# A change to a kernel

A Trainium2 kernel in raw Bass. Each change is traced through the code before it is run; then its result is given, and at the end why.

## The inputs

From the reference program:

~~~python
D_MODEL = 1024
BATCH = 1
SEQ = 256
DEPTH = 2
HEAD_DIM = 64
ROT_DIM = HEAD_DIM // 4
ROPE_THETA = 500000.0
NORM_EPS = 1e-6
Q_BLOCK = 128
D_FF = 2816
NEG_INF = -1e30
A_GROUPS = 4
A_CHUNK = 128
A_WIDTH = A_GROUPS * HEAD_DIM
B_HEADS = 12
B_KV_HEADS = 3
B_WIDTH = B_HEADS * HEAD_DIM
B_KV_WIDTH = B_KV_HEADS * HEAD_DIM
CMP_LEN = 32
CMP_STRIDE = 16
CMP_HIDDEN = 256
SLC_BLOCK = 64
SLC_TOPN = 8
WINDOW = 512
N_BRANCH = 3
FORCE_SCORE = 1e4
C_HEADS = 8
C_WIDTH = C_HEADS * HEAD_DIM
IDX_HEADS = 4
IDX_DIM = 32
IDX_ROT = IDX_DIM // 4
DSA_TOPK = 256
D_HEADS = 8
D_WIDTH = D_HEADS * HEAD_DIM
MOBA_BLOCK = 256
MOBA_TOPK = 3
EVEN_SPLITS = (2 * A_WIDTH, B_WIDTH) + (B_KV_WIDTH,) * 6 + (B_HEADS * N_BRANCH,)
ODD_SPLITS = (C_WIDTH, HEAD_DIM, HEAD_DIM, IDX_HEADS * IDX_DIM, IDX_DIM, IDX_HEADS, D_WIDTH, D_WIDTH, D_WIDTH)
EVEN_IN = sum(EVEN_SPLITS)
ODD_IN = sum(ODD_SPLITS)
MIX_OUT = A_WIDTH + B_WIDTH
N_EVEN = (DEPTH + 1) // 2
N_ODD = DEPTH // 2
RWKV_HEADS = 8
def setup_inputs(seed=0):
    out = dict(first_inputs(seed))
    for name, value in second_inputs(seed + 1).items():
        if name != "x":
            out[name + "_2"] = value
    return out
def setup_inputs(seed=0):
    import zlib
    import numpy as np
    out = dict(_drawn_inputs(seed))
    spreads = {}
    factors = {'rwkv_ln_g_2': 4.416,
     'rwkv_ln_b_2': 2.934,
     'vres_b_2': 81.53,
     'mla_q_norm_g_2': 8.0,
     'mla_kv_norm_g_2': 5.687,
     'mla_qk_norm_q_2': 8.0,
     'mla_qk_norm_k_2': 8.0,
     'gdn_norm_g_2': 3.225,
     'vres_mu_2': 8.0,
     'vres_down_2': 4.417,
     'vres_up_2': 4.374,
     'ple_norm_g_2': 2.668}
    for name, (base, spread) in spreads.items():
        noise = np.random.default_rng([zlib.crc32(name.encode()), seed]).standard_normal(out[name].shape)
        drawn = base * np.exp(spread * noise) if base else spread * noise
        out[name] = jnp.asarray(drawn.astype(out[name].dtype))
    for name, factor in factors.items():
        out[name] = (out[name] * factor).astype(out[name].dtype)
    return out
~~~

## The kernel

This version passes the check below. Parts that the changes do not touch are left out, as marked.

~~~python
from collections import namedtuple
from contextlib import ExitStack
import numpy as np
import concourse.bass as bass
from concourse import mybir
F32 = mybir.dt.float32
BF16 = mybir.dt.bfloat16
I32 = mybir.dt.int32
U32 = mybir.dt.uint32
ALU = mybir.AluOpType
ACT = mybir.ActivationFunctionType
AX = mybir.AxisListType.X
P = 128
S = 256
TB = S // P
D = 1024
KT = D // P
HD = 64
BANK = 512
GROUP = 256
A_WIDTH = 256
SEVEN_SPARE = 3 * 4 * BANK + 4 * BANK
UNIT = KT * GROUP
RING = 9 * UNIT
# ... lines 25 to 29 left out
FF_PAIRS = 11
def constant_table():
    r = np.arange(P)
    row, col = r[:, None], r[None, :]
# ... lines 34 to 63 left out
    where, at = {}, 0
# ... lines 65 to 68 left out
    return np.ascontiguousarray(np.concatenate(list(parts.values()), axis=1)), where
# ... lines 70 to 86 left out
    where, at = {}, 0
# ... lines 88 to 90 left out
    return np.ascontiguousarray(np.concatenate([np.asarray(a) for a in parts.values()], axis=1)), where
# ... lines 92 to 97 left out
    where, at = {}, 0
# ... lines 99 to 101 left out
    return np.ascontiguousarray(np.concatenate([np.asarray(a).ravel() for a in parts.values()])[None]), where
# ... lines 103 to 106 left out
    out, at = [], 0
# ... lines 108 to 119 left out
EVEN_CHUNKS = [512] * 4 + [420]
ODD_CHUNKS = [292] + [512] * 4
# ... lines 122 to 124 left out
RWKV_IN, MLA_IN, GDN_QKV = 1792, 416, 1536
def even_columns():
# ... lines 127 to 133 stand in the diff
def odd_columns():
    qc, kc, vc, qi, ki, wi, qd, kd, vd = (np.arange(n) + at for at, n in zip(
        (0, 512, 576, 640, 768, 800, 804, 1316, 1828), (512, 64, 64, 128, 32, 4, 512, 512, 512)))
    return np.concatenate([qi, ki, wi, kc, vc, qd, kd, qc, vd])
def merge_chunks(w_gate, branches, w_out):
    gates = [(0, 256), (D, 256), (256, 256), (D + 256, 256), (2 * D, 512), (512, 256), (768, 256), (D + 512, 512), (2 * D + 512, 512)]
# ... lines 140 to 142 left out
    return np.concatenate([np.ascontiguousarray(w).ravel() for w in out])
NE, QUAD, BLOCK, ROUNDS, GROUPS = 8, 4, 32, 3, 14
# ... lines 145 to 158 left out
    for at, (group, kind, i) in enumerate(mixture_units()):
# ... lines 160 to 170 left out
        for half in range(2):
# ... lines 172 to 216 left out
class Program:
    def __init__(self, nc, inp, tables):
# ... lines 219 to 222 left out
        self.before = None
        sb = lambda name, n: self.ctx.enter_context(nc.sbuf_tensor(name, [P, n], F32))
        self.ring = sb("ring", RING)
# ... lines 226 to 232 left out
        self.mean, self.rstd, self.warm = stats[:, 4:6], stats[:, 6:8], stats[:, 8:9]
# ... lines 234 to 240 left out
        self.psum = self.ctx.enter_context(nc.psum_tensor("psum", [P, 8, BANK], F32))
        self.x = self.x_sb[:].rearrange("p (b d) -> p b d", b=TB)
        self.xT = self.xT_sb[:].rearrange("p (k t) -> p k t", k=KT)
# ... lines 244 to 249 left out
        at, n = self.const_at[name]
        return self.consts[:, at:at + n]
    def col(self, name):
        at, n = self.col_at[name]
        return self.cols[:, at:at + n]
# ... lines 255 to 261 left out
        at, n = self.row_at[name]
# ... lines 263 to 268 left out
    def solo(self, engine, steps, loads=()):
# ... lines 270 to 276 left out
    def __init__(self, prog):
        self.prog = prog
# ... lines 279 to 287 left out
        self.block = self.block_ctx.__enter__()
        return self
    def semaphore(self, name):
        s = self.ctx.enter_context(self.prog.nc.semaphore(f"{name}_{self.number}"))
        self.sems.append(s)
        return s
# ... lines 294 to 297 left out
        self.prog.before = self
class Steps:
    def __init__(self, eng, sem):
        self.eng, self.sem, self.n = eng, sem, 0
# ... lines 302 to 306 left out
class Arena:
    def __init__(self, prog, at=0):
        self.prog, self.at = prog, at
    def take(self, *shape, align=1):
        n = int(np.prod(shape))
        assert self.at + n <= self.prog.arena_size, ("arena", self.at, n, self.prog.arena_size)
        v = self.prog.arena[:, self.at:self.at + n]
        self.at += n
        if len(shape) == 1:
            return v
        names = "abcd"[:len(shape)]
        kw = {names[i]: shape[i] for i in range(len(shape) - 1)}
        return v.rearrange(f"p ({' '.join(names)}) -> p {' '.join(names)}", **kw)
# ... lines 320 to 322 left out
    def __init__(self, prog, pieces):
        self.prog, self.pieces = prog, pieces
        self.arrived = {}
    def buffer(self, i):
        src, at = self.pieces[i]
        return self.prog.ring[:, at:at + src.shape[1]] if isinstance(at, int) else at
# ... lines 329 to 337 left out
    def wait(self, eng, i):
        eng.wait_ge(*self.arrived[i])
    def missing(self):
        return [i for i in range(len(self.pieces)) if i not in self.arrived]
def chunk_weights(prog, flat, widths, places, kt=KT):
    pieces, at = [], 0
# ... lines 344 to 347 left out
FFN_LAYOUTS = {
# ... lines 349 to 353 left out
    slots, sums = FFN_LAYOUTS[layout]
# ... lines 355 to 359 left out
    w.slots, w.sums, w.down = slots, sums, total + 1
    return w
def transposes(prog, sources, dst, width=P, gains=None):
    n = len(sources)
    banks = [(b, min(4, n - 4 * b)) for b in range(-(-n // 4))]
    with prog.phase() as ph:
        bank_full, emptied = ph.semaphore("bank_full"), [ph.semaphore("emptied_by_scalar"), ph.semaphore("emptied_by_vector")]
# ... lines 367 to 395 left out
    def __init__(self, prog, ph, xn, gain, scaled=True, rows=None, rstd=None):
        self.prog, self.xn, self.gain, self.scaled = prog, xn, gain, scaled
        self.rows, self.rstd = (prog.x, prog.rstd) if rows is None else (rows, rstd)
        self.piece_scaled, self.turned = ph.semaphore("piece_scaled"), ph.semaphore("turned")
        self.turned_by = [ph.semaphore("xT_by_scalar"), ph.semaphore("xT_by_vector")]
    def on_tensor(self, pe):
        prog = self.prog
        src = self.xn if self.scaled else prog.x
        for j in range(4):
            for b in range(TB):
                if self.scaled:
                    pe.wait_ge(self.piece_scaled, TB * j + b + 1)
                for i in range(2):
                    k = 2 * j + i
                    last = pe.transpose(prog.psum[:, 4 + j, i * S + b * P:i * S + (b + 1) * P],
                                        src[:, b, k * P:(k + 1) * P], prog.ident)
            last.then_inc(self.turned, 1)
# ... lines 413 to 416 left out
        prog = self.prog
# ... lines 418 to 431 left out
        prog = self.prog
# ... lines 433 to 439 left out
    def __init__(self, prog, ph, junk, order=None):
        self.prog, self.junk = prog, junk
        self.order = order or [(b, n) for b in range(TB) for n in range(2)]
        self.added, self.squared = ph.semaphore("added"), ph.semaphore("squared")
        self.mean_ready, self.rooted, self.rstd_ready = (ph.semaphore(n) for n in ("mean_ready", "rooted", "rstd_ready"))
    def on_scalar(self, act):
        prog = self.prog
# ... lines 447 to 456 left out
        prog = self.prog
# ... lines 458 to 463 left out
    def __init__(self, prog, ph, junk, order, gain, rows):
        self.prog, self.junk, self.order, self.gain, self.rows = prog, junk, order, gain, rows
        self.added, self.squared = ph.semaphore("added"), ph.semaphore("squared")
        self.gained, self.gained_squared = ph.semaphore("gained"), ph.semaphore("gained_squared")
        self.means_ready, self.rooted, self.rstds_ready = (ph.semaphore(n) for n in ("means_ready", "rooted", "rstds_ready"))
    def on_scalar(self, act):
        prog = self.prog
# ... lines 471 to 490 left out
        prog = self.prog
        first, both = prog.two_means[:, 0:2], prog.two_means[:, 2:4]
# ... lines 493 to 506 left out
        last = pe.transpose(prog.psum[:, bank, k * P:(k + 1) * P], prog.x[:, b, n * BANK + k * P:n * BANK + (k + 1) * P], prog.ident)
# ... lines 508 to 513 left out
    def __init__(self, prog, ph, junk, gain, banks, norm=True):
        self.prog, self.junk, self.gain, self.banks, self.norm = prog, junk, gain, banks, norm
        self.added, self.squared = ph.semaphore("added"), ph.semaphore("squared")
        self.turned, self.copied = ph.semaphore("first_rows_turned"), ph.semaphore("first_rows_copied")
    def on_tensor(self, pe, i):
        pe.wait_ge(self.added, i + 1)
        turn_block(self.prog, pe, FIRST_ROWS[i], self.banks[i]).then_inc(self.turned, 1)
    def on_scalar(self, act):
        prog = self.prog
# ... lines 523 to 534 left out
    def __init__(self, prog, ph, junk, gain, banks, blocks=LAST_ROWS, norm=True):
        self.prog, self.junk, self.gain, self.banks, self.blocks, self.norm = prog, junk, gain, banks, blocks, norm
        self.turned, self.copied = ph.semaphore("rows_turned"), ph.semaphore("rows_copied")
        self.squared, self.mean_ready, self.rooted, self.ready = (
            ph.semaphore(n) for n in ("entry_squared", "entry_mean_ready", "entry_rooted", "entry_rstd_ready"))
    def on_tensor(self, pe):
        for block, bank in zip(self.blocks, self.banks):
            turn_block(self.prog, pe, block, bank).then_inc(self.turned, 1)
    def wait_block(self, pe, block):
        if block in self.blocks:
            pe.wait_ge(self.copied, self.blocks.index(block) + 1)
    def on_vector(self, dve):
        for i, ((b, n), bank) in enumerate(zip(self.blocks, self.banks)):
# ... lines 548 to 554 left out
        for i, block in enumerate(self.blocks):
# ... lines 556 to 561 left out
        prog = self.prog
# ... lines 563 to 567 left out
def stay_busy(prog, pe, bank, n):
    zeros = prog.const("zero").bitcast(BF16)[:, 0:P]
    for _ in range(n):
        pe.matmul(prog.psum[:, bank, :], zeros, spread(zeros.unsqueeze(1), 4, P), start=True, stop=True)
PRODUCTS = ("P1", "P6", "P5", "P7", "P2", "P4", "P3")
FIRST_PRODUCTS = ("P1", "P2", "P5", "P6", "P7", "P4", "P3")
# ... lines 574 to 580 left out
def feed_forward(prog, weights, gain, factor=1.0, after=(), side=None, loads=None, meanwhile=None, fresh=False, exit_gain=None, then="rows", last_norm=None):
    total, psum, ring = FF_PAIRS, prog.psum, prog.ring
    mem = Arena(prog)
    base = mem.take(4096)
    entry_junk = base[:, 0:2 * BANK].rearrange("p (i n) -> p i n", i=2)
# ... lines 586 to 590 left out
    u2, v, first_gate, gate1, p1 = (mem.take(GROUP) for _ in range(5))
# ... lines 592 to 597 left out
        at = weights.slots[c % 3]
# ... lines 599 to 611 left out
        blocks = {"11": hT[:, g, 0, :], "12": hT[:, g, 1, :], "21": hT[:, g, 2, :], "22": hT[:, g, 3, :]}
# ... lines 613 to 617 left out
    made_at = lambda c, name: 7 * c + order_of(c).index(name) + 1
    posted_at = lambda c, name: 7 * c + POSTED[name]
    with prog.phase() as ph:
        made, turned, acc_made, pair_used = (ph.semaphore(n) for n in ("made", "blocks_turned", "acc_made", "pair_used"))
        x_mixed_done, summed, posted, first_posted = (
            ph.semaphore(n) for n in ("x_mixed", "weights_summed", "posted", "first_gate"))
        mixed, down_summed, settled = (ph.semaphore(n) for n in ("hidden_mixed", "down_summed", "settled"))
        silu_ready, copied, p1_copied = (ph.semaphore(n) for n in ("silu_ready", "hidden_copied", "p1_copied"))
        entry = Entry(prog, ph, entry_junk, gain, (6, 7, 3, 4), FIRST_ROWS + LAST_ROWS if fresh else LAST_ROWS)
# ... lines 627 to 804 left out
            def sums_behind(c, i):
                if c < total - 1:
                    sum_up(c + 1, i)
                else:
                    sum_down(0, i)
# ... lines 810 to 842 left out
                dve.tensor_tensor(u2, p1, bank("P6"), ALU.add).then_inc(posted, 1)
# ... lines 844 to 846 left out
                dve.tensor_tensor(v, bank("P7"), u2, ALU.add).then_inc(posted, 1)
                dve.wait_ge(posted, posted_at(c, "v"))
                dve.tensor_tensor(up[:, 1, :], bank("P5"), v, ALU.add).then_inc(posted, 1)
            def finish(c):
                dve.wait_ge(made, made_at(c, "P4"))
                dve.tensor_tensor(gate1, v, bank("P4"), ALU.subtract).then_inc(posted, 1)
# ... lines 853 to 942 left out
BLOCK_PRODUCTS = ("P1", "P2", "P5", "P6", "P3", "P7", "P4")
BLOCK_FACTORS = {"P1": ("11", "11"), "P2": ("12", "21"), "P3": ("S4", "22"), "P4": ("22", "T4"),
                 "P5": ("S1", "T1"), "P6": ("S2", "T2"), "P7": ("S3", "T3")}
class SevenProducts:
    def __init__(self, prog, ph, weights, lhsT, banks, mem, order=BLOCK_PRODUCTS):
        self.prog, self.weights, self.banks, self.order = prog, weights, banks, order
        low, high, half = slice(0, KT // 2), slice(KT // 2, KT), KT // 2
# ... lines 950 to 956 left out
        self.mixed, self.summed, self.made = (ph.semaphore(n) for n in ("rows_mixed", "weights_summed", "blocks_made"))
    def bank(self, name):
        return self.prog.psum[:, self.banks[name], :]
    def wait_made(self, eng, name):
        eng.wait_ge(self.made, self.order.index(name) + 1)
    def mix_on_vector(self, dve, i):
        out, a, b, op = (("S1", "21", "22", ALU.add), ("S2", "S1", "11", ALU.subtract),
                         ("S4", "12", "S2", ALU.subtract), ("S3", "11", "21", ALU.subtract))[i]
        if i in (1, 2):
            dve.wait_ge(self.mixed, i)
        dve.tensor_tensor(self.a[out], self.a[a], self.a[b], op).then_inc(self.mixed, 1)
    def sum_on_vector(self, dve, i):
        out, a, b = (("T1", "12", "11"), ("T2", "22", "T1"), ("T3", "22", "12"), ("T4", "T2", "21"))[i]
        if i == 0:
            self.weights.wait(dve, 0)
            self.weights.wait(dve, 1)
        elif i in (1, 3):
            dve.wait_ge(self.summed, i)
        dve.tensor_tensor(self.w[out], self.w[a], self.w[b], ALU.subtract).then_inc(self.summed, 1)
    def on_tensor(self, pe, name, wait_rows=None, fresh=True):
        left, right = BLOCK_FACTORS[name]
        if left[0] == "S":
            pe.wait_ge(self.mixed, {"S1": 1, "S2": 2, "S4": 3, "S3": 4}[left])
        if right[0] == "T":
            pe.wait_ge(self.summed, int(right[1]))
        else:
            self.weights.wait(pe, int(right[1]) - 1)
        for k in range(KT // 2):
            if wait_rows:
                wait_rows(k)
# ... lines 987 to 992 stand in the diff
        p1_copied, settled = ph.semaphore("p1_copied"), ph.semaphore("settled")
        seven = SevenProducts(prog, ph, weights, lhsT, {"P1": 0, "P2": 1, "P5": 2, "P6": 3, "P3": 4, "P7": 6, "P4": 7}, spare)
        tail = Exit(prog, ph, junk, gain, (5, 0))
        @ph.block.tensor
        def _(pe):
            for name in BLOCK_PRODUCTS:
                seven.on_tensor(pe, name)
                if name == "P6":
                    tail.on_tensor(pe, 0)
                elif name == "P7":
                    pe.wait_ge(p1_copied, 1)
                    tail.on_tensor(pe, 1)
        @ph.block.scalar
        def _(act):
            seven.wait_made(act, "P1")
            act.activation(p1, seven.bank("P1"), ACT.Copy).then_inc(p1_copied, 1)
            tail.on_scalar(act)
        @ph.block.vector
        def _(dve):
# ... lines 1012 to 1022 left out
            dve.wait_ge(p1_copied, 1)
            add(0, 0, p1).then_inc(settled, 1)
            seven.wait_made(dve, "P2")
            dve.wait_ge(settled, 1)
            add(0, 0, seven.bank("P2")).then_inc(tail.added, 1)
            seven.wait_made(dve, "P5")
            add(0, 1, seven.bank("P5")).then_inc(settled, 1)
            add(1, 1, seven.bank("P5")).then_inc(settled, 1)
# ... lines 1031 to 1046 left out
class Group:
    def __init__(self, jobs, places, opens, hide=None, mask=None, gate=None, out=()):
        self.jobs, self.places, self.opens, self.hide, self.mask, self.gate, self.out = jobs, places, opens, hide, mask, gate, out
        self.half = len(jobs[0])
        self.count = 2 * self.half
        self.n = jobs[0][0][1].shape[1]
        self.keys, self.blocks = min(self.n, P), -(-self.n // P)
        self.banks = {bank for bank, at in places}
class OutputTurn:
    def __init__(self, source, dst):
        self.source, self.dst = source, dst
def attention(prog, groups, mem, plain=None):
# ... lines 1059 to 1061 left out
    least, sums = mem.take(4, 16), mem.take(4, 16)
# ... lines 1063 to 1072 left out
    with prog.phase() as ph:
# ... lines 1074 to 1077 left out
        plain_turned, plain_copied = ph.semaphore("plain_turned"), ph.semaphore("plain_copied")
        @ph.block.tensor
        def _(pe):
            def score(i, g):
# ... lines 1082 to 1087 left out
                for j in range(g.half):
                    for x in range(2):
                        qT, kT, _ = g.jobs[x][j]
                        last = pe.matmul(psum[:, 2 * (i % 2) + x, j * g.n:(j + 1) * g.n], qT, kT, start=g.mask is None, stop=True,
                                         skip_group_check=g.mask is not None)
# ... lines 1093 to 1225 left out
def causal_groups(prog, heads, mask, out):
    groups = []
    pairs = len(heads[0])
# ... lines 1229 to 1237 left out
class RopeTables:
    def __init__(self, prog):
        self.prog = prog
        n1, n2 = prog.const_at["freq"][1], prog.const_at["freq2"][1]
        self.n1, self.n = n1, n1 + n2
        prog.cos = prog.rope[:, 0:TB * self.n].rearrange("p (b f) -> p b f", b=TB)
        prog.sin = prog.rope[:, TB * self.n:2 * TB * self.n].rearrange("p (b f) -> p b f", b=TB)
# ... lines 1245 to 1247 left out
    def begin(self, ph):
        self.step, self.wrapped_angles, self.tables = ph.semaphore("rope_step"), ph.semaphore("wrapped_angles"), ph.semaphore("rope_tables")
# ... lines 1250 to 1288 left out
def rotate_to(do, prog, v, to, first, half, work, done, count):
# ... lines 1290 to 1302 left out
def heads_of(z, at, n, width=HD):
    return z[:, :, at:at + n * width].rearrange("p b (h d) -> p b h d", h=n)
def twice(do, dst, src):
    do(do.eng.tensor_copy(dst[:, :, :, 0, :], src), do.eng.tensor_copy(dst[:, :, :, 1, :], src))
def even_mixer(prog, w_in, w_out, w_next, exit_gain):
    NH, NG = 12, 3
    PAIRS6 = NH // 2
    NC = 15
    KC, VC, Q5, A, KS, Q0, VS, VW, GL = 0, 256, 512, 640, 1152, 1536, 2176, 2368, 2560
    KPOS, FIRST = 1152, 6
    mem = Arena(prog)
# ... lines 1314 to 1316 left out
    rot = mem.take(TB, 18 * HD)
    work = mem.take(2 * TB * 8 * 8)
# ... lines 1319 to 1345 stand in the diff
        padded, summed, sums_copied, sums_turned, hid, made, copied = (
            ph.semaphore(n) for n in ("padded", "summed", "sums_copied", "sums_turned", "hidden_done", "made", "copied"))
# ... lines 1348 to 1384 stand in the diff
                    for b in range(TB):
                        last = pe.transpose(psum[:, bank, i * S + b * P:i * S + (b + 1) * P], source(b), prog.ident)
                last.then_inc(turned, 1)
            def turn_sums():
                pe.wait_ge(sums_copied, 1)
                for t in range(2):
                    last = pe.transpose(psum[:, 5, t * P:(t + 1) * P], sums[:, t * P:(t + 1) * P], prog.ident)
                last.then_inc(sums_turned, 1)
            entry.on_tensor(pe)
# ... lines 1394 to 1401 stand in the diff
            chunk(2)
            prog.wait_load(pe, "cmp_w1", "cmp_w2")
# ... lines 1404 to 1410 left out
            last.then_inc(summed, 1)
# ... lines 1412 to 1415 left out
            last.then_inc(made, 1)
# ... lines 1417 to 1420 left out
            last.then_inc(made, 1)
            pe.wait_ge(masked, 1)
            pe.wait_ge(scaled, TB)
            for b in range(TB):
# ... lines 1425 to 1427 left out
                last.then_inc(mixed, 1)
            pe.wait_ge(rotated, 2)
            pe.wait_ge(unturned, 2)
            for i in range(2):
                pe.wait_ge(copied, i + 1)
                turn(4 + i, [lambda b, t=t: rot[:, b, 3 * i * HD + t * HD:3 * i * HD + t * HD + P] for t in range(2)])
            for i, p in enumerate((5, 0)):
                pe.wait_ge(gated_out, 4 * (i + 1))
                turn(6 + i, (lambda b: raw_pair(b, p), lambda b: rot_pair(b, p)))
# ... lines 1437 to 1443 stand in the diff
                turn(4 + (p - 1), (lambda b: raw_pair(b, p), lambda b: rot_pair(b, p)))
            stay_busy(prog, pe, 2, 5)
        def fill_to(f):
            if f < 3:
                return kcvcT[:, 2 * f:2 * f + 2, :].rearrange("p i t -> p (i t)")
            if f < 5:
                return kT[:, 2 * (f - 3):2 * (f - 3) + 2, :].rearrange("p i t -> p (i t)")
            return qT[:, (5, 0, 1, 2, 3, 4)[f - 5]].rearrange("p i t -> p (i t)")
        fill_bank = lambda f: 4 + f if f < 3 else 4 + (f - 3) % 4
        @ph.block.scalar
        def _(act):
            def fill(f):
# ... lines 1456 to 1495 stand in the diff
        def gather(eng, x, done):
            name = ("cmp_pos_k", "cmp_pos_v")[x]
            n = 0
            for par in range(2):
                half = slice(par * HD, (par + 1) * HD)
                for first, count, g in ((0, 3, 0),) if par == 0 else ((0, 2, 1), (2, 1, 0)):
                    t = kcvcT[half, 3 * x + first:3 * x + first + count, :].rearrange("p g (n m) -> p g n m", m=16)
# ... lines 1503 to 1512 left out
        def _(dve):
            do = Steps(dve, step)
            def fill(f):
                dve.wait_ge(turned, f + 1)
                if f >= 5:
# ... lines 1518 to 1557 stand in the diff
            dve.tensor_copy(v_cmp[0:NC], psum[0:NC, 5, 0:NG * HD].rearrange("p (g d) -> p g d", g=NG)).then_inc(copied, 1)
            for b in range(TB):
                dve.wait_ge(mixed, b + 1)
                for g in range(4):
                    c = slice(g * HD, (g + 1) * HD)
                    dve.scalar_tensor_tensor(o[:, b, c], psum[:, 6 + b, c], prog.col("sgu_b")[:, g:g + 1],
# ... lines 1564 to 1571 stand in the diff
            for b in range(TB):
                cg = gates[:, b, :].rearrange("p (h n) -> p h n", n=3)[:, :, 0]
                do(dve.tensor_scalar(cg, cg, prog.const("cmp_any")[:, b:b + 1], None, ALU.mult))
        @ph.block.gpsimd
        def _(pool):
            plain = lambda v, at, n: v[:, :, at:at + n * HD].rearrange("p b (h d) -> p b h d", h=n)[:, :, :, 16:HD]
# ... lines 1578 to 1597 stand in the diff
    groups = []
    turned_o = Arena(prog, max(mem.at, o_end + SEVEN_SPARE))
    oT = turned_o.take(KT, S)
    gate_of = lambda b: gates[:, b, :].rearrange("p (x h n) -> p x n h", x=2, n=3)
    place = lambda p: (6 + p // 4, p % 4 * P)
    for b in range(TB):
        rows, n = slice(b * P, (b + 1) * P), (b + 1) * P
# ... lines 1605 to 1626 left out
def odd_mixer(prog, w_in, w_out, w_next, exit_gain):
    NH, NI, ID, TOP = 8, 4, 32, 64
    QI, KI, WI, KC, VC, QD, KD, QC, VD = (0, 128, 160, 164, 228, 292, 804, 1316, 1828)
# ... lines 1630 to 1632 left out
    work = mem.take(2 * TB * NH * 8)
# ... lines 1634 to 1636 left out
    xn_at = mem.at
# ... lines 1638 to 1642 left out
    xn = Arena(prog, xn_at).take(TB, D)
# ... lines 1644 to 1647 left out
    proj = lambda c, tb: psum[:, (2 * c + tb) % 4, 0:ODD_CHUNKS[c]]
    with prog.phase() as ph:
        bank_full, z_ready, z_vector = ph.semaphore("bank_full"), ph.semaphore("z_by_scalar"), ph.semaphore("z_by_vector")
        rotated, doubled, turned = ph.semaphore("rotated"), ph.semaphore("doubled"), ph.semaphore("tiles_turned")
        turned_by = [ph.semaphore("copied_by_scalar"), ph.semaphore("copied_by_vector")]
        logits, rectified, step = ph.semaphore("logits"), ph.semaphore("rectified"), ph.semaphore("vector_step")
        entry = Entry(prog, ph, xn.rearrange("p b (i n) -> p (b i) n", i=2)[:, 0:2], prog.col("mix_norm1"), (6, 7))
# ... lines 1655 to 3109 left out
    def __init__(self, prog):
        self.prog, self.at = prog, 0
    def take(self, *shape):
        n = int(np.prod(shape))
        assert self.at + n <= RING, ("ring", self.at, n)
        v = self.prog.ring[:, self.at:self.at + n]
        self.at += n
        if len(shape) == 1:
            return v
        names = "abcd"[:len(shape)]
        kw = {names[i]: shape[i] for i in range(len(shape) - 1)}
        return v.rearrange(f"p ({' '.join(names)}) -> p {' '.join(names)}", **kw)
# ... lines 3122 to 3502 left out
    def __init__(self, prog, stream, gain, side):
        self.prog, self.stream, self.gain, self.side = prog, stream, gain, side
        self.mem = Arena(prog)
        self.router = self.mem.take(KT, NE)
# ... lines 3507 to 3509 left out
    def buffer(self, c):
        return self.prog.ring[:, SLOT_AT[2 * c]:SLOT_AT[2 * c] + 2 * UNIT]
    def wait(self, eng, c):
        pass
# ... lines 3514 to 3946 left out
    def __init__(self, prog, layer):
        self.prog, self.layer, self.loaded = prog, layer, False
# ... lines 3949 to 3964 left out
    def on_tensor(self, pe, b, bank):
        if b == 0:
            self.prog.wait_load(pe, f"pT{self.layer}", f"ple_proj{self.layer}")
        else:
            pe.wait_ge(self.taken, 2 * b)
        for n in range(2):
            for i in range(2):
                last = pe.matmul(self.prog.psum[:, bank + n, :], self.pT[:, i, b * P:(b + 1) * P],
                                 self.proj[:, i, n * BANK:(n + 1) * BANK], start=(i == 0), stop=(i == 1))
        last.then_inc(self.made, 1)
# ... lines 3975 to 4186 left out
~~~

## The check

Each version is built for the chip and then run in the instruction-level simulator with its race detector on. The run must end, and the outputs must be finite and agree with the reference within bounds. A version can fail by a data race, a semaphore race, a deadlock, NaN or inf, wrong values, a read of memory that it has not written, or a refusal by the build. The simulator fills memory that was never written with NaN and refuses most reads of bytes that still belong to an earlier tile.

## Change 1, to the kernel above

~~~diff
--- before.py
+++ after.py
@@ -127,7 +127,7 @@
     a, q, kc, vc, ks, vs, kw, vw, gl = (np.arange(n) + at for at, n in zip(
         (0, 512, 1280, 1472, 1664, 1856, 2048, 2240, 2432), (512, 768, 192, 192, 192, 192, 192, 192, 36)))
     pairs = q.reshape(2, 6, HD).transpose(1, 0, 2).reshape(6, P)
-    return np.concatenate([kc, vc, pairs[5], a, ks, kw, pairs[:5].ravel(), vs, vw, gl])
+    return np.concatenate([kc, pairs[5][:HD], vc, pairs[5][HD:], a, ks, kw, pairs[:5].ravel(), vs, vw, gl])
 def even_rows():
     heads = np.arange(A_WIDTH, D).reshape(2, 6, HD).transpose(1, 0, 2)
     return np.concatenate([np.arange(A_WIDTH), heads.ravel()])
@@ -987,6 +987,124 @@
             last = pe.matmul(self.bank(name), self.a[left][:, k, :], self.w[right][:, k, :], start=(fresh and k == 0), stop=(k == KT // 2 - 1),
                              skip_group_check=not fresh)
         last.then_inc(self.made, 1)
+CHUNK_BANK = {"P1": 0, "P2": 0, "P6": 1, "P5": 2, "P3": 2, "P7": 3, "P4": 1}
+CHUNK_POSTED = (None, "u2", "v", "c22", "c21", "c12")
+class BlockedChunks:
+    def __init__(self, prog, ph, weights, widths, z, bases, sums, mixes, temps):
+        self.prog, self.weights, self.widths, self.z, self.bases, self.sums, self.temps = prog, weights, widths, z, bases, sums, temps
+        low, high = slice(0, KT // 2), slice(KT // 2, KT)
+        self.x = {"11": prog.xT[:, low, 0:P], "12": prog.xT[:, high, 0:P], "21": prog.xT[:, low, P:S], "22": prog.xT[:, high, P:S]}
+        self.x.update({f"S{i + 1}": mixes[:, i] for i in range(4)})
+        self.made, self.mixed, self.summed, self.p1_copied, self.posted, self.settled = (ph.semaphore(n) for n in (
+            "blocks_made", "rows_mixed", "weights_summed", "p1_copied", "blocks_posted", "chunks_settled"))
+    def order(self, c):
+        return PRODUCTS if c else FIRST_PRODUCTS
+    def made_at(self, c, name):
+        return 7 * c + self.order(c).index(name) + 1
+    def posted_at(self, c, name):
+        return 1 if name == "c11" else 5 * c + 1 + CHUNK_POSTED.index(name)
+    def half(self, c):
+        return self.widths[c] // 2
+    def bank(self, c, name):
+        n, h = CHUNK_BANK[name], self.half(c)
+        if c == 0 and name == "P2":
+            n = 4
+        return self.prog.psum[:, n, 0:h]
+    def block(self, c, b, n):
+        at = self.bases[c] + n * self.half(c)
+        return self.z[:, b, at:at + self.half(c)]
+    def factor(self, c, name):
+        h = self.half(c)
+        if name in ("T1", "T2", "T4"):
+            return self.sums[("T1", "T2", "T4").index(name)][:, :, 0:h]
+        w = self.weights.buffer(c).rearrange("p (k n) -> p k n", k=KT)
+        i, j = {"11": (0, 0), "12": (0, 1), "21": (1, 0), "22": (1, 1), "T3": (0, 1)}[name]
+        return w[:, i * KT // 2:(i + 1) * KT // 2, j * h:(j + 1) * h]
+    def on_tensor(self, pe, c, name):
+        left, right = BLOCK_FACTORS[name]
+        if name == "P1":
+            self.weights.wait(pe, c)
+            if c == 1:
+                pe.wait_ge(self.posted, self.posted_at(0, "u2"))
+            if c:
+                pe.wait_ge(self.settled, 4 * (c - 1) + 2)
+        elif name == "P6" and c:
+            pe.wait_ge(self.posted, self.posted_at(c - 1, "c21"))
+        elif name == "P5" and c:
+            pe.wait_ge(self.posted, self.posted_at(c - 1, "c12"))
+        elif name == "P7" and c:
+            pe.wait_ge(self.posted, self.posted_at(c - 1, "v"))
+        elif name == "P4":
+            pe.wait_ge(self.posted, self.posted_at(c, "u2"))
+        elif name == "P2" and c:
+            pe.wait_ge(self.p1_copied, c + 1)
+        elif name == "P3":
+            pe.wait_ge(self.posted, self.posted_at(c, "c22"))
+        if left[0] == "S":
+            pe.wait_ge(self.mixed, {"S1": 1, "S2": 2, "S3": 3, "S4": 4}[left])
+        if right[0] == "T":
+            pe.wait_ge(self.summed, 4 * c + int(right[1]))
+        fresh = name != "P3" and not (name == "P2" and c)
+        a, w = self.x[left], self.factor(c, right)
+        for k in range(KT // 2):
+            last = pe.matmul(self.bank(c, name), a[:, k, :], w[:, k, :], start=(fresh and k == 0), stop=(k == KT // 2 - 1),
+                             skip_group_check=True)
+        last.then_inc(self.made, 1)
+    def copy_p1(self, act, c):
+        act.wait_ge(self.made, self.made_at(c, "P1"))
+        if c:
+            act.wait_ge(self.posted, self.posted_at(c - 1, "u2"))
+        act.activation(self.temps(c)[0][:, 0:self.half(c)], self.bank(c, "P1"), ACT.Copy).then_inc(self.p1_copied, 1)
+    def settle(self, act, c, name, func=ACT.Copy):
+        b, n = {"c22": (1, 1), "c11": (0, 0), "c21": (1, 0), "c12": (0, 1)}[name]
+        to = of = self.block(c, b, n)
+        if name == "c11" and c:
+            act.wait_ge(self.made, self.made_at(c, "P2"))
+            of = self.bank(c, "P1")
+        else:
+            act.wait_ge(self.posted, self.posted_at(c, name))
+        act.activation(to, of, func, scale=self.prog.rstd[:, b:b + 1]).then_inc(self.settled, 1)
+    def mix_on_vector(self, dve, i):
+        out, a, b, op = (("S1", "21", "22", ALU.add), ("S2", "S1", "11", ALU.subtract),
+                         ("S3", "11", "21", ALU.subtract), ("S4", "12", "S2", ALU.subtract))[i]
+        if i in (1, 3):
+            dve.wait_ge(self.mixed, i)
+        dve.tensor_tensor(self.x[out], self.x[a], self.x[b], op).then_inc(self.mixed, 1)
+    def sum_on_vector(self, dve, c, i):
+        out, a, b = (("T1", "12", "11"), ("T2", "22", "T1"), ("T3", "22", "12"), ("T4", "T2", "21"))[i]
+        if i == 0:
+            self.weights.wait(dve, c)
+        elif i in (1, 3):
+            dve.wait_ge(self.summed, 4 * c + i)
+        if c and i != 2:
+            dve.wait_ge(self.made, self.made_at(c - 1, ("P5", "P6", None, "P4")[i]))
+        dve.tensor_tensor(self.factor(c, out), self.factor(c, a), self.factor(c, b), ALU.subtract).then_inc(self.summed, 1)
+    def post(self, dve, c, name):
+        h = self.half(c)
+        p1, u2, v = (t[:, 0:h] for t in self.temps(c))
+        if name == "u2":
+            dve.wait_ge(self.made, self.made_at(c, "P6"))
+            dve.wait_ge(self.p1_copied, c + 1)
+            last = dve.tensor_tensor(u2, p1, self.bank(c, "P6"), ALU.add)
+        elif name == "v":
+            dve.wait_ge(self.made, self.made_at(c, "P7"))
+            dve.wait_ge(self.posted, self.posted_at(c, "u2"))
+            last = dve.tensor_tensor(v, self.bank(c, "P7"), u2, ALU.add)
+        elif name == "c22":
+            dve.wait_ge(self.made, self.made_at(c, "P5"))
+            dve.wait_ge(self.posted, self.posted_at(c, "v"))
+            last = dve.tensor_tensor(self.block(c, 1, 1), self.bank(c, "P5"), v, ALU.add)
+        elif name == "c11":
+            dve.wait_ge(self.made, self.made_at(c, "P2"))
+            dve.wait_ge(self.p1_copied, 1)
+            last = dve.tensor_tensor(self.block(c, 0, 0), self.bank(c, "P2"), p1, ALU.add)
+        elif name == "c21":
+            dve.wait_ge(self.made, self.made_at(c, "P4"))
+            last = dve.tensor_tensor(self.block(c, 1, 0), v, self.bank(c, "P4"), ALU.subtract)
+        else:
+            dve.wait_ge(self.made, self.made_at(c, "P3"))
+            last = dve.tensor_tensor(self.block(c, 0, 1), u2, self.bank(c, "P3"), ALU.add)
+        last.then_inc(self.posted, 1)
 def add_projection(prog, weights, lhsT, junk, gain, mem, spare):
     p1, u2, v = (mem.take(BANK) for _ in range(3))
     with prog.phase() as ph:
@@ -1319,27 +1437,29 @@
     ssq, scale, gates = mem.take(TB), mem.take(TB), mem.take(TB, 36)
     kcvcT = mem.take(6, S)
     kT = mem.take(4, S)
-    xn_at = mem.at
     qT = mem.take(PAIRS6, 2, S)
     blocks = mem.take(2, 16, HD)
     sums, hidden = mem.take(S), mem.take(2, P)
     k_cmp, v_cmp = mem.take(NG * NC), mem.take(NG, HD)
     squares = mem.take(256)
-    xn = Arena(prog, xn_at).take(TB, D)
+    weight_sums = [prog.ring[:, RING - 2048 + i * 1024:RING - 1024 + i * 1024].rearrange("p (k n) -> p k n", k=KT // 2) for i in range(2)]
+    weight_sums.append(mem.take(KT // 2, GROUP))
     assert mem.at <= prog.arena_size - EVEN_WEIGHTS
+    row_mixes = qT[:, 1:5].rearrange("p i r t -> p i (r t)").rearrange("p i (k t) -> p i k t", k=KT // 2)
+    entry_junk = kcvcT[:, 0:4].rearrange("p (i m) t -> p i (m t)", i=2)
     spare = prog.even_weights
+    first_temps = kT.rearrange("p i t -> p (i t)")[:, 0:3 * GROUP].rearrange("p (i n) -> p i n", i=3)
+    last_temps = spare[:, 0:3 * GROUP].rearrange("p (i n) -> p i n", i=3)
     w1 = spare[:, 0:2 * 16 * 256].rearrange("p (x l h) -> p x l h", x=2, l=16)
     w2k = spare[:, 8192:8448].rearrange("p (t d) -> p t d", t=2)
     w2v = spare[:, 8448:8576].rearrange("p (t d) -> p t d", t=2)
     wT = spare[:, 8576:9088].rearrange("p (g t) -> p g t", g=4)
     sgu_gain = spare[:, 9088:9344]
     psum = prog.psum
-    proj = lambda c, tb: psum[:, (2 * c + tb) % 4, 0:EVEN_CHUNKS[c]]
     raw_pair = lambda b, p: z[:, b, Q5:Q5 + P] if p == 5 else z[:, b, Q0 + p * P:Q0 + (p + 1) * P]
     rot_pair = lambda b, p: rot[:, b, (16 if p == 5 else 6 + 2 * p) * HD:(18 if p == 5 else 8 + 2 * p) * HD]
     with prog.phase() as ph:
-        bank_full, z_scalar, z_vector = ph.semaphore("bank_full"), ph.semaphore("z_by_scalar"), ph.semaphore("z_by_vector")
-        doubled, unturned, rotated = ph.semaphore("doubled"), ph.semaphore("plain_copied"), ph.semaphore("rotated")
+        q5_moved, doubled, unturned, rotated = ph.semaphore("q5_moved"), ph.semaphore("doubled"), ph.semaphore("plain_copied"), ph.semaphore("rotated")
         turned = ph.semaphore("tiles_turned")
         turned_by = [ph.semaphore("copied_by_scalar"), ph.semaphore("copied_by_vector")]
         gathered = [ph.semaphore("keys_gathered"), ph.semaphore("values_gathered")]
@@ -1348,37 +1468,27 @@
         squared, mean_ready, rooted, scaled, mixed, gated_out = (
             ph.semaphore(n) for n in ("squared", "mean_ready", "rooted", "v_scaled", "mixed", "gated_out"))
         gate_ready, step, masked = ph.semaphore("gate_ready"), ph.semaphore("vector_step"), ph.semaphore("w_masked")
-        entry = Entry(prog, ph, xn.rearrange("p b (i n) -> p (b i) n", i=2)[:, 0:2], prog.col("mix_norm0"), (6, 7))
+        entry = Entry(prog, ph, entry_junk, prog.col("mix_norm0"), (6, 7))
+        blocks_of = BlockedChunks(prog, ph, w_in, EVEN_CHUNKS, z, (0, A, KPOS, KPOS + 512, VS), weight_sums, row_mixes,
+                                  lambda c: [(first_temps if c < 3 else last_temps)[:, i, :] for i in range(3)])
         @ph.block.sync
         def _(sp):
             for i in w_in.missing():
                 if i >= 4:
-                    sp.wait_ge(bank_full, TB * (i - 3))
+                    sp.wait_ge(blocks_of.made, 7 * (i - 3))
                 w_in.start(sp, i)
-            sp.wait_ge(bank_full, TB * 4)
+            sp.wait_ge(blocks_of.made, 7 * 4)
             w_out.start(sp, 0)
-            sp.wait_ge(bank_full, TB * 5)
+            sp.wait_ge(blocks_of.made, 7 * 5)
             w_out.start(sp, 1)
             for i in range(3):
                 w_next.start(sp, i)
         @ph.block.tensor
         def _(pe):
             def chunk(c):
-                w_in.wait(pe, c)
-                n = EVEN_CHUNKS[c]
-                w = w_in.buffer(c).rearrange("p (k n) -> p k n", k=KT)
-                for tb in range(TB):
-                    if c in (2, 4):
-                        pe.wait_ge((z_scalar, z_vector)[tb], {(2, 0): 1, (2, 1): 1, (4, 0): 4, (4, 1): 2}[c, tb])
-                    if c == 3:
-                        pe.wait_ge(z_scalar, 2 + tb)
-                    for k in range(KT):
-                        if c == 0 and tb == 1 and k % 4 == 0:
-                            entry.wait_block(pe, (1, k // 4))
-                        last = pe.matmul(proj(c, tb), prog.xT[:, k, tb * P:(tb + 1) * P], w[:, k, :],
-                                         start=(k == 0), stop=(k == KT - 1))
-                    last.then_inc(bank_full, 1)
-                    if c == 3 and tb == 0:
+                for name in blocks_of.order(c):
+                    blocks_of.on_tensor(pe, c, name)
+                    if c == 3 and name == "P7":
                         turn_sums()
             def turn(bank, sources):
                 for i, source in enumerate(sources):
@@ -1394,8 +1504,6 @@
             chunk(0)
             chunk(1)
             pe.wait_ge(doubled, 1)
-            pe.wait_ge(z_scalar, 1)
-            pe.wait_ge(z_vector, 1)
             tile = lambda t: (lambda b: z[:, b, (t // 3) * VC + t % 3 * HD:(t // 3) * VC + t % 3 * HD + P])
             for f in range(3):
                 turn(4 + f, (tile(2 * f), tile(2 * f + 1)))
@@ -1437,7 +1545,7 @@
             chunk(4)
             pe.wait_ge(rotated, 3)
             pe.wait_ge(unturned, 3)
-            pe.wait_ge(z_scalar, 5)
+            pe.wait_ge(blocks_of.settled, 16)
             for p in range(1, 5):
                 f = 6 + p
                 pe.wait_ge(turned_by[f % 2], (f - 4) // 2 + 1)
@@ -1456,40 +1564,39 @@
                 act.wait_ge(turned, f + 1)
                 act.activation(fill_to(f), psum[:, fill_bank(f), :], ACT.Copy, scale=-SCORE_SCALE if f >= 5 else 1.0)\
                    .then_inc(turned_by[0], 1)
+            def settle(c, func=ACT.Copy):
+                for name in ("c22", "c11", "c21", "c12"):
+                    blocks_of.settle(act, c, name, func)
             entry.on_scalar(act)
+            blocks_of.copy_p1(act, 0)
             act.wait_ge(entry.ready, 1)
-            act.wait_ge(bank_full, 1)
-            act.activation(z[:, 0, 0:512].rearrange("p (x n) -> p x n", x=2)[:, :, 0:192],
-                           proj(0, 0)[:, 0:384].rearrange("p (x n) -> p x n", x=2), ACT.Copy, scale=prog.rstd[:, 0:1])
-            act.activation(z[:, 0, Q5:Q5 + P], proj(0, 0)[:, 384:512], ACT.Copy, scale=prog.rstd[:, 0:1]).then_inc(z_scalar, 1)
-            for tb in range(TB):
-                act.wait_ge(bank_full, 3 + tb)
-                act.activation(z[:, tb, A:A + 512], proj(1, tb), ACT.Gelu_apprx_tanh, scale=prog.rstd[:, tb:tb + 1]).then_inc(z_scalar, 1)
+            settle(0)
+            blocks_of.copy_p1(act, 1)
+            settle(1, ACT.Gelu_apprx_tanh)
             fill(0)
             fill(2)
+            blocks_of.copy_p1(act, 2)
             for tb in range(TB):
-                act.wait_ge(z_scalar, 2 + tb)
+                act.wait_ge(blocks_of.settled, 8)
                 if tb:
                     act.wait_ge(squared, 1)
                 act.activation(squares, z[:, tb, A + 256:A + 512], ACT.Square, scale=1.0 / 16,
                                accum_out=ssq[:, tb:tb + 1]).then_inc(squared, 1)
-            act.wait_ge(bank_full, 5)
-            act.activation(z[:, 0, KPOS:KPOS + 512], proj(2, 0), ACT.Copy, scale=prog.rstd[:, 0:1]).then_inc(z_scalar, 1)
+            settle(2)
             act.wait_ge(mean_ready, 1)
             act.activation(scale, ssq, ACT.Sqrt).then_inc(rooted, 1)
             act.wait_ge(summed, 1)
             act.activation(sums, psum[:, 4, 0:S], ACT.Copy).then_inc(sums_copied, 1)
-            act.wait_ge(bank_full, 7)
-            act.activation(z[:, 0, KPOS + 512:KPOS + 1024], proj(3, 0), ACT.Copy, scale=prog.rstd[:, 0:1]).then_inc(z_scalar, 1)
+            blocks_of.copy_p1(act, 3)
             act.wait_ge(sums_turned, 1)
             act.activation(hidden.rearrange("p t n -> p (t n)"), psum[:, 5, 0:S], ACT.Gelu_apprx_tanh).then_inc(hid, 1)
+            settle(3)
             fill(4)
             fill(6)
-            act.wait_ge(bank_full, 9)
-            act.activation(z[:, 0, VS:VS + 420], proj(4, 0), ACT.Copy, scale=prog.rstd[:, 0:1]).then_inc(z_scalar, 1)
+            blocks_of.copy_p1(act, 4)
+            settle(4)
             act.activation(prog.warm, prog.ident[:, 0:1], ACT.Sigmoid)
-            act.wait_ge(z_scalar, 6)
-            act.wait_ge(z_vector, 4)
+            act.wait_ge(blocks_of.settled, 20)
             act.activation(gates, z[:, :, GL:GL + 36], ACT.Sigmoid).then_inc(gate_ready, 1)
             fill(8)
             fill(10)
@@ -1518,40 +1625,60 @@
                     dve.tensor_scalar(fill_to(f), psum[:, fill_bank(f), :], -SCORE_SCALE, None, ALU.mult).then_inc(turned_by[1], 1)
                 else:
                     dve.tensor_copy(fill_to(f), psum[:, fill_bank(f), :]).then_inc(turned_by[1], 1)
+            def sums_behind(c, *which):
+                for i in which:
+                    if c < len(EVEN_CHUNKS):
+                        blocks_of.sum_on_vector(dve, c, i)
+            post = lambda c, *names: [blocks_of.post(dve, c, name) for name in names]
+            blocks_of.sum_on_vector(dve, 0, 0)
             entry.on_vector(dve)
+            dve.wait_ge(entry.copied, len(entry.blocks))
+            blocks_of.mix_on_vector(dve, 0)
+            blocks_of.sum_on_vector(dve, 0, 1)
+            blocks_of.mix_on_vector(dve, 1)
             entry.mean_on_vector(dve)
+            blocks_of.mix_on_vector(dve, 2)
+            blocks_of.sum_on_vector(dve, 0, 2)
             entry.invert_on_vector(dve)
+            blocks_of.sum_on_vector(dve, 0, 3)
+            blocks_of.mix_on_vector(dve, 3)
+            post(0, "c11", "u2")
+            sums_behind(1, 0, 1)
+            post(0, "v", "c22", "c21")
+            sums_behind(1, 2, 3)
+            post(0, "c12")
             prog.wait_load(dve, "sgu_wT", "sgu_norm", "consts")
             dve.tensor_tensor(wT, wT, spread(prog.const("incl").unsqueeze(1), 4, P), ALU.mult).then_inc(masked, 1)
-            dve.wait_ge(entry.ready, 1)
-            dve.wait_ge(bank_full, 2)
-            dve.tensor_scalar(z[:, 1, 0:512].rearrange("p (x n) -> p x n", x=2)[:, :, 0:192],
-                              proj(0, 1)[:, 0:384].rearrange("p (x n) -> p x n", x=2), prog.rstd[:, 1:2], None, ALU.mult)
-            dve.tensor_scalar(z[:, 1, Q5:Q5 + P], proj(0, 1)[:, 384:512], prog.rstd[:, 1:2], None, ALU.mult).then_inc(z_vector, 1)
-            dve.wait_ge(z_scalar, 1)
-            dve.wait_ge(z_vector, 1)
+            dve.wait_ge(q5_moved, 1)
             rotate_to(do, prog, heads_of(z, Q5, 2), heads_of(rot, 16 * HD, 2), 0, 8, work, rotated, 1)
+            post(1, "u2", "v", "c22")
+            sums_behind(2, 0, 1)
+            post(1, "c21")
+            sums_behind(2, 2, 3)
+            post(1, "c12")
             fill(1)
             dve.wait_ge(turned_by[0], 1)
             dve.wait_ge(turned_by[1], 1)
             gather(dve, 0, gathered[0])
-            dve.wait_ge(bank_full, 6)
-            dve.tensor_scalar(z[:, 1, KPOS:KPOS + 512], proj(2, 1), prog.rstd[:, 1:2], None, ALU.mult).then_inc(z_vector, 1)
-            dve.wait_ge(z_scalar, 4)
-            dve.wait_ge(z_vector, 2)
-            rotate_to(do, prog, heads_of(z, KPOS, 8), heads_of(rot, 0, 8), 0, 8, work, rotated, 2)
+            post(2, "u2", "v", "c22")
+            sums_behind(3, 0, 1)
+            post(2, "c21")
+            sums_behind(3, 2, 3)
+            post(2, "c12")
             dve.wait_ge(squared, TB)
             dve.tensor_scalar(ssq, ssq, EPS, None, ALU.add).then_inc(mean_ready, 1)
+            dve.wait_ge(blocks_of.settled, 12)
+            rotate_to(do, prog, heads_of(z, KPOS, 8), heads_of(rot, 0, 8), 0, 8, work, rotated, 2)
             dve.wait_ge(rooted, 1)
             do(dve.reciprocal(scale, scale))
             for b in range(TB):
                 v = z[:, b, A + 256:A + 512]
                 dve.scalar_tensor_tensor(v, v, scale[:, b:b + 1], sgu_gain, ALU.mult, ALU.mult).then_inc(scaled, 1)
-            dve.wait_ge(bank_full, 8)
-            dve.tensor_scalar(z[:, 1, KPOS + 512:KPOS + 1024], proj(3, 1), prog.rstd[:, 1:2], None, ALU.mult).then_inc(z_vector, 1)
-            dve.wait_ge(z_scalar, 5)
-            dve.wait_ge(z_vector, 3)
-            rotate_to(do, prog, heads_of(z, KPOS + 512, 8), heads_of(rot, 8 * HD, 8), 0, 8, work, rotated, 3)
+            post(3, "u2", "v", "c22")
+            sums_behind(4, 0, 1)
+            post(3, "c21")
+            sums_behind(4, 2, 3)
+            post(3, "c12")
             dve.wait_ge(made, 1)
             dve.tensor_copy(k_cmp, psum[:, 4, 0:NG * NC]).then_inc(copied, 1)
             dve.wait_ge(made, 2)
@@ -1564,8 +1691,9 @@
                                              z[:, b, A + g * HD:A + (g + 1) * HD], ALU.add, ALU.mult).then_inc(gated_out, 1)
             fill(3)
             fill(5)
-            dve.wait_ge(bank_full, 10)
-            dve.tensor_scalar(z[:, 1, VS:VS + 420], proj(4, 1), prog.rstd[:, 1:2], None, ALU.mult).then_inc(z_vector, 1)
+            dve.wait_ge(blocks_of.settled, 16)
+            rotate_to(do, prog, heads_of(z, KPOS + 512, 8), heads_of(rot, 8 * HD, 8), 0, 8, work, rotated, 3)
+            post(4, "u2", "v", "c22", "c21", "c12")
             fill(7)
             fill(9)
             dve.wait_ge(gate_ready, 1)
@@ -1578,20 +1706,19 @@
             for x in range(2):
                 last = pool.memset(blocks[:, x, :, NG * NC:HD], 0.0)
             last.then_inc(padded, 1)
-            pool.wait_ge(z_scalar, 1)
-            pool.wait_ge(z_vector, 1)
             first = z[:, :, 0:512].rearrange("p b (x n) -> p b x n", x=2)
+            pool.wait_ge(blocks_of.settled, 4)
+            pool.tensor_copy(z[:, :, Q5:Q5 + P].rearrange("p b (x n) -> p b x n", x=2), first[:, :, :, 192:256]).then_inc(q5_moved, 1)
+            pool.wait_ge(q5_moved, 1)
             pool.tensor_copy(first[:, :, :, 192:256], first[:, :, :, 0:64]).then_inc(doubled, 1)
             pool.tensor_copy(plain(rot, 16 * HD, 2), plain(z, Q5, 2)).then_inc(unturned, 1)
             pool.wait_ge(turned_by[0], 2)
             pool.wait_ge(turned_by[1], 1)
             pool.wait_ge(unturned, 1)
             gather(pool, 1, gathered[1])
-            pool.wait_ge(z_scalar, 4)
-            pool.wait_ge(z_vector, 2)
+            pool.wait_ge(blocks_of.settled, 12)
             pool.tensor_copy(plain(rot, 0, 8), plain(z, KPOS, 8)).then_inc(unturned, 1)
-            pool.wait_ge(z_scalar, 5)
-            pool.wait_ge(z_vector, 3)
+            pool.wait_ge(blocks_of.settled, 16)
             pool.tensor_copy(plain(rot, 8 * HD, 8), plain(z, KPOS + 512, 8)).then_inc(unturned, 1)
             pool.wait_ge(unturned, 3)
             pool.wait_ge(gathered[1], 6)
~~~

### Trace

1. The hunks in order.
 - `even_columns`: chunk 0 becomes kc, q5 low half, vc, q5 high half.
 - New class `BlockedChunks`: seven half-width products per chunk in PSUM banks 0 to 3 (chunk 0's P2 in bank 4), semaphores `made`, `mixed`, `summed`, `p1_copied`, `posted`, `settled`.
 - Memory: `xn` goes. `weight_sums` takes the ring's last 2048 columns plus 1024 new arena columns. `row_mixes` lies on `qT[:, 1:5]`, `entry_junk` on `kcvcT`, temporaries on `kT` or the w1 part of `spare`. `proj` goes.
 - SP waits move from `bank_full` to `made`.
 - Tensor: `chunk` rewritten, `z_scalar`/`z_vector` waits removed, one replaced by `settled` 16.
 - Scalar: `copy_p1` and `settle`. Vector: sums, mixes and posts. Pool: q5 moved into place, then doubling.

2. Column order. Block (b, 0) of chunk 0 lands at z columns 0..255: kc 0..191, q5 low 192..255. Block (b, 1) is vc 256..447, q5 high 448..511. Pool copies `first[:, :, :, 192:256]` to Q5 after `settled` 4, waits `q5_moved` 1, then overwrites 192..255 with 0..63. VC = 256 still holds. Vector's rotation waits `q5_moved`. Consistent.

3. Counters. Chunk 0 posts c11, u2, v, c22, c21, c12 as 1..6; `posted_at(0, "u2")` = 0+1+1 = 2. Chunk 1's u2 is 5+1+1 = 7, and chunk 4's c12 is 26. `made` runs 7 per chunk to 35, `settled` 4 per chunk to 20. Each counter has one incrementing engine, so no wait can be met by a different engine's increment.

4. Algebra. T1 = 12-11, T2 = 22-T1, T3 = 22-12 in place over block 12 (no product uses raw 12), T4 = T2-21. c11 = P1+P2, u2 = P1+P6, v = u2+P7, c22 = v+P5, c21 = v-P4, c12 = u2+(P5+P3), with P3 accumulating on bank 2. P2 accumulates on bank 0 when c > 0. Both accumulate with `start` false after a `start` product in the same columns, as the Trainium skill's PSUM page requires of a group. Values look right.

5. Is xT complete when a product reads it, now that `entry.wait_block` is gone? P1 and P2 of chunk 0 read row block 0 only. P5 waits `mixed` 1, and Vector mixes only after `entry.copied` reaches `len(entry.blocks)`. P4 with "22" follows P5 on the tensor queue. That chain covers row block 1.

6. Sums reuse. T1 of chunk c waits P5 of c-1, T2 waits P6, T4 waits P4. T3 lives in the chunk's own weights, whose slot is reloaded only at `made` 7*(i-3). The places of `w_in`, `w_out` and the ring's ninth unit are in left-out lines; an overlap cannot be judged.

7. Temporaries. `copy_p1(c)` waits u2 of c-1, the last reader of p1 (c11 of chunk 0 is posted earlier). Chunks 3 and 4 use the w1 bytes; Scalar passes `summed` 1 before `copy_p1(act, 3)`, after the compression matmuls signal. `fill(4)` overwrites v in `kT` only after `settle(3)`, which waits posts later than chunk 2's. `row_mixes` are overwritten by fills 7 to 10, whose `turned` increments follow chunk 4 on the tensor queue; the skill's tensor page says matmuls complete in program order. These hold. The arena grows 1024 columns (4 KiB per partition); `arena_size` is not printed.

8. Banks within the chunks. Bank 0: P2 waits `p1_copied` c+1; the next P1 waits `settled` 4(c-1)+2, that is c11. Bank 1: P4 waits u2, the next P6 waits c21. Bank 2: P3 waits c22, the next P5 waits c12. Bank 3: the next P7 waits v. Each guard covers the next chunk's product.

9. Deadlock? Scalar's `settle(0)` needs posts up to 6, which need P3 of chunk 0; P1 of chunk 1 needs only `settled` 2. `fill(0)` needs chunk 1 finished, whose P2 needs `copy_p1(1)`, already issued. In chunk 3, `turn_sums` after P7 needs `sums_copied`, issued before `copy_p1(3)`; P2 comes later. No cycle in printed lines.

10. What follows chunk 4 in the same banks? The tensor queue ends with four `turn(4 + (p - 1), ...)` in banks 4 to 7 and then `stay_busy(prog, pe, 2, 5)`, which writes all 512 columns of bank 2 with `start=True`. Formerly chunk 4 sat in (8+tb)%4 = banks 0 and 1, and bank 2 had been drained as proj(3, 0), covered by the `z_scalar` 5 wait. Now bank 2 holds P5+P3 of chunk 4, columns 0..209, read by Vector in `dve.tensor_tensor(self.block(c, 0, 1), u2, self.bank(c, "P3"), ALU.add)`.

11. Does a tensor wait after `chunk(4)` imply that read is done?
 - `rotated` 3 comes from the rotation placed before `post(4, ...)`.
 - `unturned` 3 is Pool's, after `settled` 16.
 - `settled` 16 covers chunk 3 only; chunk 4 needs 20.
 - The p loop has f = 7, 8, 9, 10: `turned_by[1]` 2, `turned_by[0]` 3, `turned_by[1]` 3, `turned_by[0]` 4. Vector's third increment is `fill(5)`, before `post(4, ...)`; Scalar's fourth is `fill(6)`, before `copy_p1(4)`.
 - Within chunk 4 the last wait is c22 posted, value 24; c12 is 26.
 `turn` and `stay_busy` contain no waits. c12 waits for P3, but nothing makes the filler matmuls wait for c12.

12. Vector must do c21 and then c12 after P3, while the tensor engine goes on through sixteen transposes to bank 2. The finishing order may usually favour Vector, but no semaphore orders it. The skill's PSUM page says that a TensorE write and a VectorE read of one bank and quadrant at once collide, without arbitration.

13. Ranking: values, counters and waits inside the chunks hold, and no earlier deadlock appears. The unordered pair on bank 2, filler write against chunk 4's c12 read, is present on every schedule for a detector that goes by ordering. The forecast is a data race there.

Verdict before the run: it fails with a data race (chance of passing: 7 in 100).

### Result

The version failed with a data race.

~~~text
PsumBankConflict: PSUM bank conflict (core 0): DVE READ(psum) and the earlier PE WRITE(psum) both use PSUM bank 2, partitions 0-31, and nothing orders them: the earlier instruction is PE instruction #655 and engine DVE is only synchronized with PE instructions through #635.
Prior Instruction I-1981 :  PE Matmult out=[dt.float32@psum_set+1024:[[4096, 128], [1, 512]]] in=[dt.bfloat16@constants_set+256:[[4476, 128], [0, 4], [1, 128]], dt.bfloat16@constants_set+256:[[4476, 128], [1, 128]]] start_tensor_calc=True stop_tensor_calc=True tile_size=(128, 128) tile_position=(0, 0) 
Current Instruction I-2273 : DVE TensorTensor wait:S[blocks_made_2]>=35 out=[dt.float32@arena_set+2386:[[27928, 128], [1, 210]]] in=[dt.float32@arena_set+18840:[[27928, 128], [1, 210]], dt.float32@psum_set+1024:[[4096, 128], [1, 210]]] op=AluOpType.add  update:S[blocks_posted_2]++1
~~~

## Trying a fix

Step 10 finds the PE side: `stay_busy(prog, pe, 2, 5)` writes bank 2, which is `psum_set+1024`. The DVE read of 210 columns, waiting for `blocks_made_2` 35, is chunk 4's c12. Step 11 shows the gap; a PE wait for `posted` 26 before the filler supplies it.

~~~diff
--- before.py
+++ after.py
@@ -1551,4 +1551,5 @@
                 pe.wait_ge(turned_by[f % 2], (f - 4) // 2 + 1)
                 turn(4 + (p - 1), (lambda b: raw_pair(b, p), lambda b: rot_pair(b, p)))
+            pe.wait_ge(blocks_of.posted, blocks_of.posted_at(4, "c12"))
             stay_busy(prog, pe, 2, 5)
         def fill_to(f):
~~~

`posted_at(4, "c12")` is 26, the last of Vector's 26 posts, so the filler matmuls now follow the read of bank 2. Vector reaches that post with nothing from the tensor engine beyond `made` 35 and the earlier turns, so the wait closes no cycle. The four turns write banks 4 to 7 and stay clear of the chunk banks. What remains is a later fault that this one hid, in places of left-out lines or in the values; that risk is modest. Chance of passing: 86 in 100.

The patched version passed the check.

The pass confirms that waiting for c12's post before the filler closes the fault and no other one shows; it was not run on a chip. It cures the fault with no order beyond what bank 2 needs, and gives up only the overlap of the filler with chunk 4's last posts. The forecast's turns in "banks 4 to 7" are clear of the banks of chunks 1 to 4, but chunk 0's P2 used bank 4, long before. No other printed place needs the mend. Before its last posts Vector also needs the compression's `made` 2 and `mixed` 2, both of which the tensor engine signals before chunk 4, so the new wait still closes no cycle.

## Why change 1 failed

A tensor write to a PSUM bank and quadrant has to be ordered after the last read of that bank and quadrant by another engine. In the old kernel bank 2 held `proj(3, 0)`, and `pe.wait_ge(z_scalar, 5)` covered its read. An overlap of the two raises an error and spoils data; filler landing first would leave zeros in place of P5+P3. The chip hazard is real; whether timing reaches it is not run.

The trace in hindsight. The trace's forecast was right. Steps 10 and 11 decided it: the bank named, and every tensor wait after `chunk(4)` shown to stop short of c12.

Step 9 is false in "P1 of chunk 1 needs only `settled` 2": it also waits for the chunk's weights, and for `posted` 2, which `settled` 2 already implies because Scalar settles c22 first, after `posted` 4; u2 is posted without waiting on chunk 1, so no deadlock follows. Step 12 is false if "Vector must do c21 and then c12 after P3" puts c21 after P3: c21 waits for P4 and may run before P3. Step 11's last wait, for c22, is the last on `posted` alone: P3 then also waits for `mixed` 4, which was reached in chunk 0 and orders nothing here.

Step 6 left the ring overlap open, and step 7 the arena size; both rest on left-out lines. The patched version keeps those layouts, so its pass settles both for the check.

To carry over. When a change moves accumulation to other PSUM banks, recheck every later tensor write to those banks, filler matmuls with a fixed bank included: a wait on the tensor queue must imply that the bank's new last reader has finished.
